# Causal-block skipping in the prompt attention's weight transposes, and a reworked expert-weight prefetch in the MoE stage

A Trainium2 kernel in raw Bass, reviewed for correctness before it was run.

## The reference

~~~python
import math, functools
import jax, jax.numpy as jnp
from jax import lax
import numpy as np
D_MODEL = 1024
BATCH = 1
SEQ = 1024
DEPTH = 1
DEC_BATCH = 8
DEC_SEQ = 1
PAST_LEN = 256
PAGE_SIZE = 128
N_HEADS = 8
HEAD_DIM = 64
V_DIM = 2 * HEAD_DIM
QK_WIDTH = N_HEADS * 2 * HEAD_DIM
ATTN_WIDTH = N_HEADS * V_DIM
ROPE_THETA = 10000.0
Q_BLOCK = 128
POOL_WINDOWS = (2, 4, 8, 16)
POOL_GROUPS = len(POOL_WINDOWS)
POOL_GROUP_DIM = 128
POOL_WIDTH = POOL_GROUPS * POOL_GROUP_DIM
POOL_OUT_DIM = D_MODEL // POOL_GROUPS
POOL_BUF = max(POOL_WINDOWS) - 1
N_BRANCHES = 2
IN_COLS = 2 * QK_WIDTH + ATTN_WIDTH + POOL_WIDTH + N_BRANCHES * D_MODEL
N_GROUPS = 4
EXPERTS_PER_GROUP = 4
N_EXPERTS = N_GROUPS * EXPERTS_PER_GROUP
TOP_K_IN_GROUP = 2
EXPERT_FF = D_MODEL // 4
LN_EPS = 1e-5
SUBLN_EPS = 1e-5
N_MOD = 6
kernel_name = "hybrid_pool_diffattn_hmoe_decode_step"
def layer_norm(x, g, b):
    xf = x.astype(jnp.float32)
    mu = jnp.mean(xf, axis=-1, keepdims=True)
    var = jnp.mean(jnp.square(xf - mu), axis=-1, keepdims=True)
    return ((xf - mu) * lax.rsqrt(var + LN_EPS) * g.astype(jnp.float32) + b.astype(jnp.float32)).astype(x.dtype)
def head_rmsnorm(o, g):
    of = o.astype(jnp.float32)
    y = of * lax.rsqrt(jnp.mean(jnp.square(of), axis=-1, keepdims=True) + SUBLN_EPS) * g.astype(jnp.float32)
    return y.astype(o.dtype)
def rope(x, pos):
    half = HEAD_DIM // 2
    inv = ROPE_THETA ** (-jnp.arange(half, dtype=jnp.float32) / half)
    ang = pos.astype(jnp.float32)[:, None] * inv[None, :]
    cos = jnp.cos(ang)[:, None, None, :]
    sin = jnp.sin(ang)[:, None, None, :]
    xf = x.astype(jnp.float32)
    x1, x2 = xf[..., :half], xf[..., half:]
    return jnp.concatenate([x1 * cos - x2 * sin, x2 * cos + x1 * sin], axis=-1).astype(x.dtype)
def diff_weights(scores, lam):
    p = jax.nn.softmax(scores, axis=-1)
    return p[:, :, 0] - lam * p[:, :, 1]
def attend_prompt(q, k, v, lam):
    b, s = q.shape[0], q.shape[1]
    nb = s // Q_BLOCK
    qb = q.reshape(b, nb, Q_BLOCK, N_HEADS, 2, HEAD_DIM).transpose(1, 0, 2, 3, 4, 5)
    k_pos = jnp.arange(s)
    scale = HEAD_DIM ** -0.5
    def one_block(args):
        i, q_i = args
        sc = jnp.einsum('bqhmd,bkhmd->bhmqk', q_i, k, preferred_element_type=jnp.float32) * scale
        q_pos = i * Q_BLOCK + jnp.arange(Q_BLOCK)
        mask = k_pos[None, :] <= q_pos[:, None]
        sc = jnp.where(mask, sc, -jnp.inf)
        w = diff_weights(sc, lam)
        return jnp.einsum('bhqk,bkhv->bqhv', w.astype(v.dtype), v)
    out = lax.map(one_block, (jnp.arange(nb), qb))
    return out.transpose(1, 0, 2, 3, 4).reshape(b, s, N_HEADS, V_DIM)
def attend_sample(q, k_new, v_new, lam, k_past, v_past):
    s1 = q.shape[1]
    p = k_past.shape[1]
    scale = HEAD_DIM ** -0.5
    sc_past = jnp.einsum('bqhmd,bkhmd->bhmqk', q, k_past, preferred_element_type=jnp.float32) * scale
    sc_new = jnp.einsum('bqhmd,bkhmd->bhmqk', q, k_new, preferred_element_type=jnp.float32) * scale
    causal = jnp.arange(s1)[None, :] <= jnp.arange(s1)[:, None]
    sc_new = jnp.where(causal, sc_new, -jnp.inf)
    w = diff_weights(jnp.concatenate([sc_past, sc_new], axis=-1), lam).astype(v_new.dtype)
    return (jnp.einsum('bhqk,bkhv->bqhv', w[..., :p], v_past)
            + jnp.einsum('bhqk,bkhv->bqhv', w[..., p:], v_new))
def pool_mixer(u_buf, u_new, start_pos, w_pool, pool_scale):
    bt, s = u_new.shape[0], u_new.shape[1]
    u_ext = jnp.concatenate([u_buf, u_new], axis=1)
    uf = u_ext.astype(jnp.float32)
    cs = jnp.concatenate([jnp.zeros((bt, 1, POOL_WIDTH), jnp.float32), jnp.cumsum(uf, axis=1)], axis=1)
    pos = start_pos + jnp.arange(s)
    outs = []
    for g, win in enumerate(POOL_WINDOWS):
        sl = slice(g * POOL_GROUP_DIM, (g + 1) * POOL_GROUP_DIM)
        top = cs[:, POOL_BUF + 1:POOL_BUF + 1 + s, sl]
        bot = cs[:, POOL_BUF + 1 - win:POOL_BUF + 1 - win + s, sl]
        cnt = jnp.minimum(win, pos + 1).astype(jnp.float32)[None, :, None]
        outs.append((top - bot) / cnt - uf[:, POOL_BUF:, sl])
    pooled = jnp.concatenate(outs, axis=-1).reshape(bt, s, POOL_GROUPS, POOL_GROUP_DIM).astype(u_new.dtype)
    mixed = jnp.einsum('bsgc,gcd->bsgd', pooled, w_pool).reshape(bt, s, D_MODEL) * pool_scale
    return mixed, u_ext[:, -POOL_BUF:]
def hier_moe(h, w_group, b_group, w_router, b_router, w_e_gate, w_e_up, w_e_down):
    bt, s, d = h.shape
    t = h.reshape(bt * s, d)
    n_tok = t.shape[0]
    g_logits = (t @ w_group + b_group).astype(jnp.float32)
    g_prob = jax.nn.softmax(g_logits, axis=-1)
    g_idx = jnp.argmax(g_logits, axis=-1)
    p_g = jnp.take_along_axis(g_prob, g_idx[:, None], axis=-1)
    e_logits = (t @ w_router + b_router).astype(jnp.float32).reshape(n_tok, N_GROUPS, EXPERTS_PER_GROUP)
    e_sel = jnp.take_along_axis(e_logits, g_idx[:, None, None], axis=1)[:, 0]
    top_v, top_i = lax.top_k(e_sel, TOP_K_IN_GROUP)
    top_w = jax.nn.softmax(top_v, axis=-1) * p_g
    within = jnp.sum(jax.nn.one_hot(top_i, EXPERTS_PER_GROUP, dtype=jnp.float32) * top_w[..., None], axis=1)
    combine = (jax.nn.one_hot(g_idx, N_GROUPS, dtype=jnp.float32)[:, :, None] * within[:, None, :])
    combine = combine.reshape(n_tok, N_EXPERTS).astype(h.dtype)
    hg = jnp.einsum('td,edf->tef', t, w_e_gate)
    hu = jnp.einsum('td,edf->tef', t, w_e_up)
    act = jax.nn.silu(hg) * hu * combine[:, :, None]
    return jnp.einsum('tef,efd->td', act, w_e_down).reshape(bt, s, d)
def decoder_layer(x, c, start_pos, attend, pool_buf, lam_init, alpha,
                  w_ada, b_ada, w_in, lambda_q1, lambda_k1, lambda_q2, lambda_k2, subln_g,
                  w_pool, pool_scale, w_out, ln1_g, ln1_b,
                  w_group, b_group, w_router, b_router, w_e_gate, w_e_up, w_e_down, ln2_g, ln2_b):
    bt, s = x.shape[0], x.shape[1]
    mod = (jax.nn.silu(c) @ w_ada + b_ada)[:, None, :]
    sh1, sc1, g1, sh2, sc2, g2 = jnp.split(mod, N_MOD, axis=-1)
    h = x * (1 + sc1) + sh1
    proj = h @ w_in
    q, k, v, u, gates = jnp.split(
        proj, [QK_WIDTH, 2 * QK_WIDTH, 2 * QK_WIDTH + ATTN_WIDTH, 2 * QK_WIDTH + ATTN_WIDTH + POOL_WIDTH], axis=-1)
    pos = start_pos + jnp.arange(s)
    q = rope(q.reshape(bt, s, N_HEADS, 2, HEAD_DIM), pos)
    k = rope(k.reshape(bt, s, N_HEADS, 2, HEAD_DIM), pos)
    v = v.reshape(bt, s, N_HEADS, V_DIM)
    lam = (jnp.exp(jnp.sum(lambda_q1.astype(jnp.float32) * lambda_k1.astype(jnp.float32)))
           - jnp.exp(jnp.sum(lambda_q2.astype(jnp.float32) * lambda_k2.astype(jnp.float32))) + lam_init)
    o = attend(q, k, v, lam)
    attn_out = (head_rmsnorm(o, subln_g) * (1.0 - lam_init)).reshape(bt, s, ATTN_WIDTH)
    pool_out, new_pool = pool_mixer(pool_buf, u, start_pos, w_pool, pool_scale)
    g_pool, g_attn = jnp.split(jax.nn.sigmoid(gates), N_BRANCHES, axis=-1)
    merged = g_pool * pool_out + g_attn * attn_out
    x = layer_norm(alpha * x + (1 + g1) * (merged @ w_out), ln1_g, ln1_b)
    h2 = x * (1 + sc2) + sh2
    x = layer_norm(alpha * x + (1 + g2) * hier_moe(h2, w_group, b_group, w_router, b_router,
                                                     w_e_gate, w_e_up, w_e_down), ln2_g, ln2_b)
    return x, k, v, new_pool
def setup_inputs(seed: int = 0) -> dict:
    key = jax.random.key(seed)
    ks = jax.random.split(key, 32)
    n_pages = PAST_LEN // PAGE_SIZE
    n_used = DEC_BATCH * n_pages
    n_phys = (n_used * 5) // 4
    beta = (8.0 * DEPTH) ** -0.25
    f32 = jnp.float32
    nrm = lambda k, shp, s: jax.random.normal(k, shp, f32) * s
    page_table = jax.random.permutation(ks[0], n_phys)[:n_used].reshape(DEC_BATCH, n_pages).astype(jnp.int32)
    return {
        "x_prompt": nrm(ks[1], (BATCH, SEQ, D_MODEL), 1.0),
        "x_sample": nrm(ks[2], (DEC_BATCH, DEC_SEQ, D_MODEL), 1.0),
        "cache_k": nrm(ks[3], (DEPTH, n_phys, PAGE_SIZE, N_HEADS, 2, HEAD_DIM), 1.0),
        "cache_v": nrm(ks[4], (DEPTH, n_phys, PAGE_SIZE, N_HEADS, V_DIM), 1.0),
        "state_pool": nrm(ks[5], (DEPTH, DEC_BATCH, POOL_BUF, POOL_WIDTH), 1.0),
        "page_table": page_table,
        "c_prompt": nrm(ks[6], (BATCH, D_MODEL), 1.0),
        "c_sample": nrm(ks[7], (DEC_BATCH, D_MODEL), 1.0),
        "w_ada": nrm(ks[8], (DEPTH, D_MODEL, N_MOD * D_MODEL), 0.25 * D_MODEL ** -0.5),
        "b_ada": nrm(ks[9], (DEPTH, N_MOD * D_MODEL), 0.01),
        "w_in": nrm(ks[10], (DEPTH, D_MODEL, IN_COLS), D_MODEL ** -0.5),
        "lambda_q1": nrm(ks[11], (DEPTH, HEAD_DIM), 0.1),
        "lambda_k1": nrm(ks[12], (DEPTH, HEAD_DIM), 0.1),
        "lambda_q2": nrm(ks[13], (DEPTH, HEAD_DIM), 0.1),
        "lambda_k2": nrm(ks[14], (DEPTH, HEAD_DIM), 0.1),
        "subln_g": 1.0 + nrm(ks[15], (DEPTH, V_DIM), 0.01),
        "w_pool": nrm(ks[16], (DEPTH, POOL_GROUPS, POOL_GROUP_DIM, POOL_OUT_DIM), POOL_GROUP_DIM ** -0.5),
        "pool_scale": 1.0 + nrm(ks[17], (DEPTH, D_MODEL), 0.01),
        "w_out": nrm(ks[18], (DEPTH, D_MODEL, D_MODEL), beta * D_MODEL ** -0.5),
        "ln1_g": 1.0 + nrm(ks[19], (DEPTH, D_MODEL), 0.01),
        "ln1_b": nrm(ks[20], (DEPTH, D_MODEL), 0.01),
        "w_group": nrm(ks[21], (DEPTH, D_MODEL, N_GROUPS), D_MODEL ** -0.5),
        "b_group": nrm(ks[22], (DEPTH, N_GROUPS), 0.01),
        "w_router": nrm(ks[23], (DEPTH, D_MODEL, N_EXPERTS), D_MODEL ** -0.5),
        "b_router": nrm(ks[24], (DEPTH, N_EXPERTS), 0.01),
        "w_e_gate": nrm(ks[25], (DEPTH, N_EXPERTS, D_MODEL, EXPERT_FF), D_MODEL ** -0.5),
        "w_e_up": nrm(ks[26], (DEPTH, N_EXPERTS, D_MODEL, EXPERT_FF), D_MODEL ** -0.5),
        "w_e_down": nrm(ks[27], (DEPTH, N_EXPERTS, EXPERT_FF, D_MODEL), beta * EXPERT_FF ** -0.5),
        "ln2_g": 1.0 + nrm(ks[28], (DEPTH, D_MODEL), 0.01),
        "ln2_b": nrm(ks[29], (DEPTH, D_MODEL), 0.01),
    }
def reference(x_prompt, x_sample, cache_k, cache_v, state_pool, page_table, c_prompt, c_sample,
              w_ada, b_ada, w_in, lambda_q1, lambda_k1, lambda_q2, lambda_k2, subln_g,
              w_pool, pool_scale, w_out, ln1_g, ln1_b,
              w_group, b_group, w_router, b_router, w_e_gate, w_e_up, w_e_down, ln2_g, ln2_b):
    alpha = (2.0 * DEPTH) ** 0.25
    db = x_sample.shape[0]
    past_len = page_table.shape[1] * PAGE_SIZE
    xp, xs = x_prompt, x_sample
    kp_rows, vp_rows, pool_p, ks_rows, vs_rows, pool_s = [], [], [], [], [], []
    for l in range(DEPTH):
        lam_init = 0.8 - 0.6 * math.exp(-0.3 * l)
        weights = (w_ada[l], b_ada[l], w_in[l], lambda_q1[l], lambda_k1[l], lambda_q2[l], lambda_k2[l], subln_g[l],
                   w_pool[l], pool_scale[l], w_out[l], ln1_g[l], ln1_b[l],
                   w_group[l], b_group[l], w_router[l], b_router[l], w_e_gate[l], w_e_up[l], w_e_down[l],
                   ln2_g[l], ln2_b[l])
        zero_buf = jnp.zeros((xp.shape[0], POOL_BUF, POOL_WIDTH), xp.dtype)
        xp, kp, vp, pp = decoder_layer(xp, c_prompt, 0, attend_prompt, zero_buf, lam_init, alpha, *weights)
        k_past = cache_k[l][page_table].reshape(db, past_len, N_HEADS, 2, HEAD_DIM)
        v_past = cache_v[l][page_table].reshape(db, past_len, N_HEADS, V_DIM)
        attend_s = functools.partial(attend_sample, k_past=k_past, v_past=v_past)
        xs, kn, vn, ps = decoder_layer(xs, c_sample, past_len, attend_s, state_pool[l], lam_init, alpha, *weights)
        kp_rows.append(kp); vp_rows.append(vp); pool_p.append(pp)
        ks_rows.append(kn); vs_rows.append(vn); pool_s.append(ps)
    return (xp, xs, jnp.stack(kp_rows), jnp.stack(vp_rows), jnp.stack(pool_p),
            jnp.stack(ks_rows), jnp.stack(vs_rows), jnp.stack(pool_s))
_drawn_inputs = setup_inputs
def setup_inputs(seed=0):
    import zlib
    import numpy as np
    out = dict(_drawn_inputs(seed))
    spreads = {}
    factors = {'b_ada': 3.198,
     'lambda_k1': 4.429,
     'lambda_q2': 4.554,
     'lambda_k2': 5.681,
     'subln_g': 49.837,
     'pool_scale': 41.386,
     'ln1_b': 4.178,
     'b_group': 5.252,
     'b_router': 22.522,
     'ln2_g': 29.679,
     'ln2_b': 32.011,
     'ln1_g': 3.95}
    for name, (base, spread) in spreads.items():
        noise = np.random.default_rng([zlib.crc32(name.encode()), seed]).standard_normal(out[name].shape)
        drawn = base * np.exp(spread * noise) if base else spread * noise
        out[name] = __import__('jax').numpy.asarray(drawn.astype(out[name].dtype))
    for name, factor in factors.items():
        out[name] = (out[name] * factor).astype(out[name].dtype)
    return out
~~~

## The kernel before

This version passed the check below.

Parts that the change does not touch are left out, as marked.

~~~python
from contextlib import ExitStack
import numpy as np
import concourse.bass as bass
from concourse import mybir
F32 = mybir.dt.float32
F32R = mybir.dt.float32r
BF16 = mybir.dt.bfloat16
I32 = mybir.dt.int32
U32 = mybir.dt.uint32
ALU = mybir.AluOpType
ACT = mybir.ActivationFunctionType
AX = mybir.AxisListType
P = 128
D = 1024
KC = D // P
SEQ = 1024
NS = 8
T = SEQ + NS
PIECE = T // 3
NT = SEQ // P
H = 8
HD = 64
SCALE = HD ** -0.5
PAGES = 2
PAST = PAGES * P
N_PHYS = 20
WIN = (2, 4, 8, 16)
BUF = 15
NG = 4
EPG = 4
NE = NG * EPG
FF = 256
ALPHA = 2.0 ** 0.25
LAM_INIT = 0.2
EPS = 1e-5
NMOD = 6
LANE = 32
EXPERT_LANES = P // LANE
STEPS = (2 * T + NE * (LANE - 1)) // LANE // EXPERT_LANES
SUBTILES = STEPS * EXPERT_LANES
SLOTS = STEPS * P
QC, KCOL, VC, UC, GPC, GAC = 0, 1024, 2048, 3072, 3584, 4608
BIG = 3.0e38
CONST_COLS = {}
# ... lines 45 to 49 left out
NCONST = _at
NHELD = CONST_COLS["row"][0]
def constants():
# ... lines 53 to 62 left out
    put("delta", np.tile(np.eye(NS).reshape(1, 64), (P, 1)))
# ... lines 64 to 121 left out
def _build(nc, ctx, I, O):
    def sb(name, shape, dt):
        return ctx.enter_context(nc.sbuf_tensor(name, shape, dt))
    def sem(name):
        return ctx.enter_context(nc.semaphore(name))
    def dram(name, shape, dt=F32):
        return nc.dram_tensor(name, shape, dt, kind="Internal").ap()
    NR = 29184
    NF = 22442
    at_r = (nc.sbuf_base + 31) // 32 * 32
    R = sb("R", [P, NR], F32R)
    E = nc.alloc_sbuf_tensor_at("E", [P, NR], F32, offset=at_r)
    F = sb("F", [P, NF], F32)
# ... lines 135 to 154 left out
    S = ctx.enter_context(nc.psum_tensor("S", [P, 2048], F32))
    T0 = ctx.enter_context(nc.psum_tensor("T0", [P, 512], F32))
    AB = ctx.enter_context(nc.psum_tensor("AB", [P, 1024], F32))
    OB = ctx.enter_context(nc.psum_tensor("OB", [P, 512], F32))
    TB = [T0, AB[:, 0:512]]
    PB = AB[:, 512:1024]
# ... lines 161 to 207 left out
    def apart(eng):
        eng.sem_inc(waits_apart, 1)
    v_chain, a_chain, p_chain = sem("vector_chain"), sem("scalar_chain"), sem("gpsimd_chain")
    f = Pool_(F, NF)
# ... lines 212 to 214 left out
    AW = 256
# ... lines 216 to 227 left out
    NADA = NMOD * D // AW
    EARLY = 8
    CHUNK = [0, 4, 1, 5, 2, 6, 3, 7] + list(range(EARLY, NADA))
    ABUF = [n % 3 for n in range(EARLY)] + [(n - EARLY) % 3 for n in range(EARLY, NADA)]
    LANES = 4
    LW = AW // LANES
# ... lines 234 to 303 left out
    KV = f.take(16 * P, 16, P)
    q32, k32, v32 = f.take(T), f.take(T), f.take(T)
    assert f.at - 3 * T >= ada_one + KC * AW // 2 - KC * P
    swp = [f.take(PIECE) for _ in range(2)]
    wraw2 = [f.take(KC * P, KC, P) for _ in range(2)]
    wraw = wraw2
    assert f_pool <= f.at - 2 * KC * P and f.at - KC * P <= NF - 1344
    kvso = f.take(P)
    vso, kso = kvso[0:NS, :], kvso[32:32 + NS, :]
    ps32 = f.take(PAST + 2)
    os32 = ps32[:, 0:P]
    W8 = f.take(128, 16, 8)
    Bd = sqr[:, 0:1024].rearrange("p (b f) -> p b f", b=8)
    r2 = Pool_(R, NR)
    r2.at = r_heads
    qhl = [r2.take(SEQ) for _ in range(2)]
    khl = [r2.take(SEQ) for _ in range(2)]
    vhl = [r2.take(SEQ, 8, P) for _ in range(2)]
    wt = [[r2.take(512, 2, 256) for _ in range(2)] for _ in range(2)]
    def ev(name, per, first=0):
        return Event(sem(name), per, first)
    s_ready, smax, exp_done, comb = ev("s_ready", 8), ev("smax", 8), ev("exp_done", 8), ev("comb", 8)
    t_ready, wt_hi, wt_lo, pv_done = ev("t_ready", 10), ev("wt_hi", 10), ev("wt_lo", 10), ev("pv_done", 10)
    o_copied = ev("o_copied", 4)
    kt_ready, kt_copied = ev("kt_ready", 5), ev("kt_copied", 5)
    qk_hi, qk_lo, v_hi, v_lo = ev("qk_hi", 1), ev("qk_lo", 1), ev("v_hi", 1), ev("v_lo", 1)
    bd_done, qbc_ready, sT_done, sT_ready = ev("bd_done", 1), ev("qbc_ready", 1), ev("sT_done", 1), ev("sT_ready", 1)
    smx_done, sexp_done, pn_done = ev("smx_done", 1), ev("sexp_done", 1), ev("pn_done", 1)
    qbc_used = ev("qbc_used", 2)
    pnT_ready, w8_done, os_ready, os_copied = ev("pnT_ready", 1), ev("w8_done", 1), ev("os_ready", 1), ev("os_copied", 1)
    osT_ready, osT_copied = ev("osT_ready", 1), ev("osT_copied", 1)
    sq_done, ms_ready, ln_done, rst_done = ev("sq_done", 1), ev("ms_ready", 3), ev("ln_done", 3), ev("rst_done", 1)
    gate0_used = ev("gate0_used", 3)
    merged = ev("merged", 1)
# ... lines 338 to 359 left out
    lane_sum, lane_sel = [at(7344 + P * i, P) for i in range(2)], at(7600, 20)
    lane_bank = [OB[:, 256 + P * i:256 + P * i + P] for i in range(2)]
    lanes_ready, lanes_copied = Again(pnT_ready.sem, H), Again(w8_done.sem, H)
    assert f.at <= NF - 704
# ... lines 364 to 367 left out
    WB = [AB[:, :], S[:, 0:1024], S[:, 1024:2048]]
    off3 = resum[:, 0:1]
    TABLES = 13
# ... lines 371 to 418 left out
    WEIGHTS = KC * 2 * FF + 2 * D
# ... lines 420 to 468 left out
    COLS = (QC, KCOL, VC, GPC, GAC)
    U_CHUNKS = 4
    N_CHUNKS = 5 * H
# ... lines 472 to 486 left out
    PBANK = (PB, TB[1])
    UBANK = (TB[1], TB[1], TB[1], Sb[0])
    POOLBANK = [(TB[0], OB, PB)[n % 3] for n in range(18)] + [(TB[0], OB)[n % 2] for n in range(18, 24)]
    def late_after(n):
        return [EARLY + 2 + n + (n > 5) + (n > 8) + e for e in range(2 if n in (5, 8) else 1)]
    SQBANK = (Sb[1], Sb[3], TB[0])
    SQLAST = (Sb[2], OB, TB[0])
    LAST = 9 + 15 * (H - 1)
    def chunk_split(eng, s):
        eng.wait_ge(w_hi.sem, U_CHUNKS + s + 1)
        eng.wait_ge(w_lo.sem, U_CHUNKS + s + 1)
    def raw_landed(s):
        return 16 * (U_CHUNKS // 2 + s // 2 + 1)
    def copied(eng, g):
        eng.wait_ge(piece_copied.sem, 3 * U_CHUNKS + g + 1)
    def ready(eng, g):
        eng.wait_ge(piece_ready.sem, 3 * U_CHUNKS + g + 1)
    def block_rows(h, i):
        return Wt[:, (8 * h + i) % 3, :]
    def group(n):
        p = (0, 1, 1, 2, 2, 2, 3, 3, 3, 3)[n]
        return p, n - p * (p + 1) // 2
    block = ctx.enter_context(nc.Block())
    @block.sync
    def _(sp):
        with nc.allow_non_contiguous_dma(reason="small tables by feature"):
            sp.dma_start(cst[:, :], I["cst"][:, 0:NHELD]).then_inc(ld_c, 16)
            sp.dma_start(crow[0:1, :], I["c_prompt"]).then_inc(ld_c, 16)
            sp.dma_start(crow[1:9, :], I["c_sample"]).then_inc(ld_c, 16)
            def mod_store(n):
                sp.dma_start(mod_d[:, CHUNK[n] * AW:(CHUNK[n] + 1) * AW], modrow[ABUF[n]][0:9, 0:AW]).then_inc(ada_st[ABUF[n]], 16)
            def ada(n):
                b, col = ABUF[n], CHUNK[n] * AW
                if ada_turn(n) > 1:
                    sp.wait_ge(ada_row, max(m for m in range(n) if ABUF[m] == b) + 1)
                if n >= EARLY + 3:
                    mod_store(n - 3)
                sp.dma_start(adaw[b], w_ada[:, :, col:col + AW]).then_inc(ld_ada[b], 16)
# ... lines 525 to 537 left out
            sp.dma_start(pt[:, :], I["page_table"].rearrange("b j -> (b j)").rearrange("(o n) -> o n", o=1)).then_inc(ld_small, 16)
            for m, name in enumerate(("lambda_q1", "lambda_k1", "lambda_q2", "lambda_k2")):
                sp.dma_start(lamv[:, m, :], I[name].to_broadcast([P, 64])).then_inc(ld_small, 16)
            def wchunk(col, b):
                sp.dma_start(wraw[b], w_in[:, :, bass.ds(col, P)]).then_inc(w_landed[b], 16)
            wchunk(UC, 0)
            ada(EARLY)
# ... lines 545 to 704 left out
            def load_gate_up(e, j, q):
                k = slice(4 * q, 4 * q + 4)
                sp.dma_start(gu[j][:, k, 0:FF], I["w_e_gate"][0, bass.ds(e, 1)].rearrange("a (k p) n -> p (a k) n", p=P)[:, k, :]).then_inc(gu_landed[j][q].sem, 16)
                sp.dma_start(gu[j][:, k, FF:2 * FF], I["w_e_up"][0, bass.ds(e, 1)].rearrange("a (k p) n -> p (a k) n", p=P)[:, k, :]).then_inc(gu_landed[j][q].sem, 16)
            def load_down(e, j):
                sp.dma_start(dn[j], I["w_e_down"][0, bass.ds(e, 1)].rearrange("a (k p) n -> p (a k) n", p=P)).then_inc(dn_landed[j].sem, 16)
            def expert(j, n):
                return sp.value_load(te[0:1, j * STEPS + n:j * STEPS + n + 1], min_val=0, max_val=NE - 1)
            sp.wait_ge(wout_ready, NT + 1)
            for q in range(2):
                load_gate_up(0, 0, q)
            load_down(0, 0)
            for b in range(3):
                sp.wait_ge(ada_st[b], 16 * ABUF[EARLY:].count(b))
            sp.wait_ge(u_st, 16 * 8)
            sp.wait_ge(kvs_st, 32 * H)
            for b in range(2):
                sp.wait_ge(x1_st[b], 16 * (5 if b == 0 else 4))
                sp.wait_ge(h2_st[b], 16 * (5 if b == 0 else 4))
            sp.wait_ge(te_ready, 1)
            first = [None] + [expert(j, 0) for j in range(1, EXPERT_LANES)]
            for q in range(2):
                for j in range(1, EXPERT_LANES):
                    load_gate_up(first[j], j, q)
            for j in range(1, EXPERT_LANES):
                load_down(first[j], j)
            stage_end(sp, 1)
            def next_gate_up(n, j, q):
                e, prior = expert(j, n), expert(j, n - 1)
                with sp.If(e != prior):
                    load_gate_up(e, j, q)
                with sp.Else():
                    sp.sem_inc(gu_landed[j][q].sem, 32)
            def next_down(n, j):
                e, prior = expert(j, n), expert(j, n - 1)
                with sp.If(e != prior):
                    load_down(e, j)
                with sp.Else():
                    sp.sem_inc(dn_landed[j].sem, 16)
            sp.dma_start(g2b, mod_d[0:1, 5 * D:6 * D].to_broadcast([P, D])).then_inc(tab5, 16)
            sp.dma_start(l2g, I["ln2_g"].to_broadcast([P, D])).then_inc(tab5, 16)
            sp.dma_start(l2b, I["ln2_b"].to_broadcast([P, D])).then_inc(tab5, 16)
            for n in range(1, STEPS + 1):
                for q in range(2):
                    if n < STEPS:
                        sp.wait_ge(gu_used, 2 * n - 1 + q)
                        for j in range(EXPERT_LANES):
                            next_gate_up(n, j, q)
                if n >= 2:
                    sp.wait_ge(dn_used, n - 1)
                    for j in range(EXPERT_LANES):
                        next_down(n - 1, j)
                if 8 <= n < 8 + NT:
                    t = n - 8
                    sp.dma_start(x5[t], x1_d[t * P:(t + 1) * P, :]).then_inc(x5_landed[t // 4].sem, 16)
                if n == 8 + NT:
                    sp.dma_start(x5[NT][0:NS, :], x1_d[SEQ:T, :]).then_inc(x5_landed[2].sem, 16)
            for b in range(2):
                sp.wait_ge(y_st[b], 16 * (STEPS // 2))
            stage_end(sp, 2)
            sp.dma_start(g2s[0:NS, :], mod_d[1:9, 5 * D:6 * D]).then_inc(tab5, 16)
            for t in range(NT + 1):
                out_ready.wait(sp, t + 1)
                sp.dma_start(y_p[t * P:(t + 1) * P, :] if t < NT else y_s, ya[t][0:P if t < NT else NS, :]).then_inc(out_st.sem, 16)
            out_st.wait(sp, 16 * (NT + 1))
    @block.tensor
    def _(pe):
        mm, tr = nc.tensor.matmul, nc.tensor.transpose
        def mm3(out, w, m, start=True, stop=True):
            mm(out, w[0], m[1], start=start, stop=False)
            mm(out, w[1], m[0], start=False, stop=False)
# ... lines 776 to 778 left out
        for k in range(KC):
            last = tr(TB[0][:, 9 * k:9 * k + 9], crow[0:9, k * P:(k + 1) * P], ident[0:9, 0:9])
        last.then_inc(cT_done, 1)
        pe.wait_ge(cT_copied, 1)
# ... lines 783 to 789 left out
        def modulation(n):
# ... lines 791 to 793 left out
            for q in range(2):
                last = tr(OB[:, 9 * q:9 * q + 9], modrow[n % 3][0:9, q * P:(q + 1) * P], ident[0:9, 0:9])
            last.then_inc(modT_done, 1)
        def x_columns(q):
            for m in range(4 * q, 4 * q + 4):
# ... lines 799 to 802 left out
                for t in range(4):
                    last = tr(TB[m % 2][:, t * P:(t + 1) * P], xr[:, 4 * (m % 2) + t, (m // 2) * P:(m // 2 + 1) * P], ident)
                last.then_inc(xT_done, 1)
        for n in range(EARLY):
# ... lines 807 to 846 left out
        def turn_u(g):
# ... lines 848 to 850 left out
            tr(UBANK[g][0:BUF, 0:P], ubuf[g % 2][:, 16 + SEQ - BUF:16 + SEQ], ident)
            tr(UBANK[g][0:NS, P:2 * P], ubuf[g % 2][:, 16 + SEQ:16 + T], ident).then_inc(uT_ready, 1)
        def pooling(g):
            pe.wait_ge(pool_split, 2 * (g + 1))
# ... lines 855 to 889 left out
        def kv_rows(h, n):
# ... lines 891 to 896 left out
            if n < 4:
                rows = (k32, v32)[n // 2]
                for t in range(4):
                    last = tr(bank[:, t * P:(t + 1) * P], rows[:, (4 * (n % 2) + t) * P:(4 * (n % 2) + t + 1) * P], ident)
            else:
                tr(bank[0:NS, 0:P], k32[:, SEQ:T], ident)
                last = tr(bank[0:NS, P:2 * P], v32[:, SEQ:T], ident)
            last.then_inc(kt_ready.sem, 1)
        def scores(h, i):
            if i:
                exp_done.wait(pe, h, i - 1)
            else:
                qk_hi.wait(pe, h, 0)
                qk_lo.wait(pe, h, 0)
                if h:
                    exp_done.wait(pe, h - 1, 7)
            if i == 4 and h:
                ln_done.wait(pe, h - 1, 1)
            L = (i + 1) * P
            for a in range(0, L, 512):
                n = min(512, L - a)
                for x, y in ((0, 1), (1, 0), (0, 0)):
                    for m in range(2):
                        half = slice(HD * m, HD * m + HD)
                        mm(S[:, m * SEQ + a:m * SEQ + a + n], qhl[x][half, i * P:(i + 1) * P], khl[y][half, a:a + n],
                           start=(x == 0 and y == 1), stop=(x == 0 and y == 0), skip_group_check=True)
            for m in range(2):
                last = mm(S[:, m * SEQ + i * P:m * SEQ + L], identb[:, :], maskb[:, :], start=False, stop=True, skip_group_check=True)
            last.then_inc(s_ready.sem, 1)
        def turn(h, n):
            p, g = group(n)
            if g == 0:
                comb.wait(pe, h, 2 * p + 1)
            if n == 1 and h:
                ln_done.wait(pe, h - 1, 2)
            if n == 0:
                if h:
                    wt_lo.wait(pe, h - 1, 9)
            elif n == 3:
                sexp_done.wait(pe, h, 0)
            elif n == 5:
                w8_done.wait(pe, h, 0)
            elif n == 6:
                osT_copied.wait(pe, h, 0)
            else:
                wt_lo.wait(pe, h, n - 1)
            for j in range(2):
                for t in range(2):
                    last = tr(TB[0][:, (2 * j + t) * P:(2 * j + t + 1) * P],
                              block_rows(h, 2 * p + t)[:, (2 * g + j) * P:(2 * g + j + 1) * P], ident)
            last.then_inc(t_ready.sem, 1)
        def product(h, n):
            p, g = group(n)
            if n == 0:
                v_lo.wait(pe, h, 0)
                if h:
                    o_copied.wait(pe, h - 1, 3)
            elif g == 0:
                o_copied.wait(pe, h, p - 1)
            wt_lo.wait(pe, h, n)
            for j in range(2):
                last = mm3(OB[:, 0:256], [v[:, 2 * g + j, :] for v in vhl], [w[:, j, :] for w in wt[n % 2]],
                           start=(g == 0 and j == 0), stop=(g == p and j == 1))
            last.then_inc(pv_done.sem, 1)
        def queries(h):
            kt_copied.wait(pe, h, 4)
            bd_done.wait(pe, h, 0)
            for b in range(2):
                last = mm(Sb[1 + 2 * b], ones, Bd[:, 4 * b:4 * b + 4, :], start=True, stop=True)
            last.then_inc(qbc_ready.sem, 1)
        def squares(h):
            sq_done.wait(pe, h, 0)
            if h < H - 1:
                qbc_used.wait(pe, h + 1, 1)
                wt_lo.wait(pe, h + 1, 0)
            else:
                wt_lo.wait(pe, h, 9)
                o_copied.wait(pe, h, 3)
                exp_done.wait(pe, h, 7)
            for c in range(3):
                mm((SQBANK if h < H - 1 else SQLAST)[c][:, 0:PIECE], ones, sqr[:, c * PIECE:(c + 1) * PIECE], start=True, stop=True).then_inc(ms_ready.sem, 1)
        def page_rows(h):
            sT_done.wait(pe, h, 0)
            wt_lo.wait(pe, h, 2)
            for j in range(2):
                tr(TB[0][0:16, j * P:(j + 1) * P], sT[:, j, :], ident)
            mm(TB[0][0:16, PAST:PAST + 1], sE[:, :, :], ones[:, 0:1], start=True, stop=True).then_inc(sT_ready.sem, 1)
        def page_columns(h):
            pn_done.wait(pe, h, 0)
            wt_lo.wait(pe, h, 4)
            for j in range(2):
                tr(TB[0][:, j * 16:j * 16 + 16], ps32[0:16, j * P:(j + 1) * P], ident[0:16, 0:16])
            mm(TB[0][0:NS, 32:33], const("sel")[0:16, :], ps32[0:16, PAST:PAST + 1], start=True, stop=True).then_inc(pnT_ready.sem, 1)
        def page_values(h):
            w8_done.wait(pe, h, 0)
            wt_lo.wait(pe, h, 5)
            pe.wait_ge(v_landed, (h + 1) * 256)
            mm(TB[0][0:NS, 0:P], dgw[0:NS, :], vso, start=True, stop=False, skip_group_check=True)
            for r in range(4):
                for j in range(4):
                    last = mm(TB[0][32 * j:32 * j + NS, 0:P], W8[:, 4 * r + j, :], KV[:, 4 * r + j, :],
                              start=(r == 0 and j > 0), stop=(r == 3), skip_group_check=True)
            last.then_inc(os_ready.sem, 1)
        def sample_columns(h):
# ... lines 1001 to 1156 left out
        def logits(n):
            t, rows = at3(n)
            lanes_copied.wait(pe, n + 1)
            mm(OB[0:rows, 20 * t:20 * t + 20], lane_sum[n % 2][:, 0:rows], lane_sel, start=True, stop=True, skip_group_check=True).then_inc(rl_ready, 1)
        ta, tb = (lambda n: turn_rows3(n, 0, T0)), (lambda n: turn_rows3(n, 1, T0))
        pe.wait_ge(tab_landed, 16 * TABLES)
        BETWEEN = {4: ((), (lambda: ta(0),), (), (lambda: tb(0),)),
# ... lines 1164 to 1186 left out
        pe.wait_ge(tec_done, 1)
        mm(PB[0:1, 64:64 + SUBTILES], tec[0:SUBTILES, :], ident[0:SUBTILES, 0:SUBTILES], start=True, stop=True).then_inc(teT_ready, 1)
        for c in range(2):
            pe.wait_ge(onehots, c + 1)
# ... lines 1191 to 1204 left out
        def gate_up(n):
# ... lines 1206 to 1208 left out
            for q in range(2):
                pe.wait_ge(xT_done_, 2 * n + q + 1)
                for j in range(EXPERT_LANES):
                    gu_landed[j][q].wait(pe, 32 * (n + 1))
                for k in range(4 * q, 4 * q + 4):
                    for j in range(EXPERT_LANES):
# ... lines 1215 to 1224 left out
        def down(n):
            pe.wait_ge(avT_done, n + 1)
            for j in range(EXPERT_LANES):
                dn_landed[j].wait(pe, 16 * (n + 1))
            if n:
                pe.wait_ge(y_copied, n)
            for q in range(2):
                for c in range(2):
                    for j in range(EXPERT_LANES):
                        rows = slice(LANE * j, LANE * j + LANE)
                        last = mm(Sb[2 + q][rows, :], aT[:, c, rows], dn[j][:, c, 512 * q:512 * q + 512],
                                  start=(c == 0), stop=(c == 1), skip_group_check=True)
            last.then_inc(dn_used, 1)
        turn_rows(0)
        for n in range(STEPS):
# ... lines 1240 to 1273 left out
    def _(act):
        A = Chain(act, a_chain)
# ... lines 1276 to 1340 left out
        def take(g):
# ... lines 1342 to 1354 left out
            if n < 9:
                act_((q32, k32, v32)[n // 3][:, cols], bank).then_inc(piece_copied.sem, 1)
            elif n < 12:
                turn = 3 * h + n - 9
# ... lines 1359 to 1363 left out
                elif turn >= 2:
                    act.wait_ge(gate0_used.sem, turn - 1)
                act_(gate0[turn % 2] if h < H - 1 else q32[:, cols], bank, ACT.Tanh, scale=0.5).then_inc(piece_copied.sem, 1)
            else:
                act_((gate1 if h < H - 1 else k32)[:, cols], bank, ACT.Tanh, scale=0.5).then_inc(piece_copied.sem, 1)
            if g % 3 == 2 and g // 3 + 2 < N_CHUNKS and g != 8:
                split(g // 3 + 2)
        def rows(h, n):
            kt_ready.wait(act, h, n)
            if n == 0 and h:
                act.wait_ge(kout_st, h * 16)
                act.wait_ge(vout_st, h * 16)
                act.wait_ge(kvs_st, h * 32)
                v_lo.wait(act, h - 1, 0)
                os_ready.wait(act, h - 1, 0)
            if n == 0 and h == 0:
                for b in range(3):
                    act.wait_ge(ada_st[b], 16 * ABUF[EARLY:].count(b))
# ... lines 1382 to 1393 left out
        def operands_v(h):
            if h:
                pv_done.wait(act, h - 1, 9)
            kt_copied.wait(act, h, 3)
            act_(vhl[0], vt32).then_inc(v_hi.sem, 1)
        def exps(h, i):
            L = (i + 1) * P
            smax.wait(act, h, i)
            if i or h:
                comb.wait(act, h, i - 1)
            act_(Pr[:, 0, 0:L], S[:, 0:L], ACT.Exp, bias=nmax[:, 0:1], accum_out=esum[:, 0:1])
            act_(Pr[:, 1, 0:L], S[:, SEQ:SEQ + L], ACT.Exp, bias=nmax[:, 1:2], accum_out=esum[:, 1:2]).then_inc(exp_done.sem, 1)
        def weights(h, n):
            t_ready.wait(act, h, n)
            if n >= 2 or h:
                pv_done.wait(act, h, n - 2)
            act_(wt[n % 2][0], TB[0][:, :].rearrange("p (a b) -> p a b", a=2)).then_inc(wt_hi.sem, 1)
        def outputs(h, p):
            pv_done.wait(act, h, (p + 1) * (p + 2) // 2 - 1)
            if p == 0 and h:
                merged.wait(act, h - 1, 0)
            act_(O32[:, 256 * p:256 * p + 256], OB[:, 0:256]).then_inc(o_copied.sem, 1)
        def squares(h):
            o_copied.wait(act, h, 3)
            osT_copied.wait(act, h, 0)
            if h < H - 1:
                qbc_ready.wait(act, h + 1, 0)
            act_(sqr, O32, ACT.Square).then_inc(sq_done.sem, 1)
        def inverse_rms(h):
            for c in range(3):
                ms_ready.wait(act, h, c)
                act_(sqr[:, c * PIECE:(c + 1) * PIECE], (SQBANK if h < H - 1 else SQLAST)[c][:, 0:PIECE], ACT.Ln, scale=1.0 / P, bias=const("eps")).then_inc(ln_done.sem, 1)
# ... lines 1426 to 1690 left out
        def silu4(n):
            act.wait_ge(gu_used, 2 * n + 2)
            if n:
                act.wait_ge(av_done, n)
            act_(silu, Sb[n % 2][:, 0:FF], ACT.Silu).then_inc(silu_ok, 1)
        def rows_out(n):
            b = n % 2
            act.wait_ge(dn_used, n + 1)
            if n == 0:
                act.wait_ge(ws_copied, 1)
            if n >= 2:
                act.wait_ge(y_st[b], 16 * (n // 2))
            act_(yv[b], S[:, 1024:2048], ACT.Copy, scale=wslot[:, n:n + 1]).then_inc(y_copied, 1)
            act.wait_ge(y_copied, n + 1)
            act.dma_start(y_d[n * P:(n + 1) * P, :], yv[b]).then_inc(y_st[b], 16)
        for n in range(STEPS):
            silu4(n)
            if n:
                rows_out(n - 1)
        rows_out(STEPS - 1)
        stage_end(act, 2)
        def total(t):
            rows = P if t < NT else NS
            sum5.wait(act, t + 1)
            act_(x5[t][0:rows, :], WB[t % 3][0:rows, :], ACT.Identity, accum_out=total5[t % 3][0:rows, :]).then_inc(total_done.sem, 1)
        def squared(t):
            rows = P if t < NT else NS
            mean_done.wait(act, t + 1)
            act_(WB[t % 3][0:rows, :], WB[t % 3][0:rows, :], ACT.Square, bias=nmean5[t % 3][0:rows, :], accum_out=square5[t % 3][0:rows, :]).then_inc(square_done.sem, 1)
            square_done.wait(act, t + 1)
            act_(rstd5[t % 3][0:rows, :], square5[t % 3][0:rows, :], ACT.Sqrt, scale=1.0 / D, bias=const("eps")[0:rows, :]).then_inc(std5.sem, 1)
        act_(rstd5[0], const("eps"), ACT.Sqrt)
        total(0)
        for t in range(1, NT + 1):
            squared(t - 1)
# ... lines 1726 to 1728 left out
    def _(dve):
        V = Chain(dve, v_chain)
        TT, TS, STT = nc.vector.tensor_tensor, nc.vector.tensor_scalar, nc.vector.scalar_tensor_tensor
# ... lines 1732 to 1742 left out
        V(nc.vector.tensor_copy(maskb[:, :], const("mask")))
        V(nc.vector.tensor_copy(identb[:, :], ident))
        V(nc.vector.tensor_copy(trib[:, :], const("tri")))
        V(nc.vector.tensor_copy(onesb[:, :], ones))
# ... lines 1747 to 1817 left out
        def rope(g):
            h, n = kind(g)
            turn = 6 * h + n
            cols = slice((n % 3) * PIECE, (n % 3 + 1) * PIECE)
            rows, other = (q32, k32)[n // 3][:, cols], swp[turn % 2]
            dve.wait_ge(swap_landed[turn % 2], 64 * (turn // 2 + 1))
            V(TT(rows, rows, cosT[:, cols], ALU.mult))
            V(TT(other, other, sinT[:, cols], ALU.mult))
            TT(rows, rows, other, ALU.add).then_inc(piece_rope.sem, 1)
        def operands_qk(h):
# ... lines 1828 to 1830 left out
            qk_hi.wait(dve, h, 0)
            V(STT(out=qhl[1], in0=q32[:, 0:SEQ], scalar=SCALE, in1=qhl[0].bitcast(F32), op0=ALU.mult, op1=ALU.subtract))
            TT(khl[1], k32[:, 0:SEQ], khl[0].bitcast(F32), ALU.subtract).then_inc(qk_lo.sem, 1)
        def operands_v(h):
            v_hi.wait(dve, h, 0)
            TT(vhl[1], vt32, vhl[0].bitcast(F32), ALU.subtract).then_inc(v_lo.sem, 1)
        def sample_queries(h):
            if h == 0:
# ... lines 1839 to 1841 left out
                V(nc.vector.memset(os32, 0.0))
            TT(Bd, ident.rearrange("p (o f) -> p o f", o=1).to_broadcast([P, 8, P]),
               qs.rearrange("p (b o) -> p b o", o=1).to_broadcast([P, 8, P]), ALU.mult).then_inc(bd_done.sem, 1)
        def maxima(h, i):
            L = (i + 1) * P
            s_ready.wait(dve, h, i)
            if i < 4:
                nc.vector.tensor_reduce(nmax[:, 0:1], S[:, 0:L], AX.X, ALU.max, negate=True)
                nc.vector.tensor_reduce(nmax[:, 1:2], S[:, SEQ:SEQ + L], AX.X, ALU.max, negate=True).then_inc(smax.sem, 1)
            else:
                nc.vector.tensor_reduce(nmax, S[:, :].rearrange("p (m n) -> p m n", m=2)[:, :, 0:L], AX.X, ALU.max, negate=True).then_inc(smax.sem, 1)
        def combine(h, i):
            L = (i + 1) * P
            exp_done.wait(dve, h, i)
            V(nc.vector.reciprocal(resum, esum))
            V(TT(resum[:, 1:2], resum[:, 1:2], neglam, ALU.mult))
            rows = block_rows(h, i)
            if 8 * h + i >= 3:
                old, j = divmod(8 * h + i - 3, 8)
                p = j // 2
                t_ready.wait(dve, old, (p + 1) * (p + 2) // 2 - 1)
            if i % 2 == 0:
                V(nc.vector.memset(rows[:, L:L + P], 0.0))
            w = rows[:, 0:L]
            V(TS(w, Pr[:, 0, 0:L], resum[:, 0:1], None, ALU.mult))
            STT(out=w, in0=Pr[:, 1, 0:L], scalar=resum[:, 1:2], in1=w, op0=ALU.mult, op1=ALU.add).then_inc(comb.sem, 1)
        def weights(h, n):
            wt_hi.wait(dve, h, n)
            TT(wt[n % 2][1], TB[0][:, :].rearrange("p (a b) -> p a b", a=2), wt[n % 2][0].bitcast(F32), ALU.subtract).then_inc(wt_lo.sem, 1)
        def page_products(h):
            qbc_ready.wait(dve, h, 0)
            dve.wait_ge(k_landed, (h + 1) * 256)
            for q in range(2):
                kv = KV[:, 8 * q:8 * q + 8, :].rearrange("p (b j) f -> p b j f", j=2)
                qb = Sb[1 + 2 * q].rearrange("p (b o f) -> p b o f", b=4, o=1).to_broadcast([P, 4, 2, P])
                TT(kv, kv, qb, ALU.mult).then_inc(qbc_used.sem, 1)
        def page_scores(h):
            qbc_used.wait(dve, h, 1)
            for j in range(PAGES):
                V(rsum(sT[:, j, :].rearrange("p (b m) -> p b m", m=2),
                       KV.rearrange("p (b j) (m d) -> p b j m d", j=2, m=2)[:, :, j]))
            V(TT(qs, qs, ks, ALU.mult))
            TT(sE, qs.rearrange("p (b o) -> p b o", o=1).to_broadcast([P, 8, 2]),
               const("half").rearrange("p (o m) -> p o m", o=1).to_broadcast([P, 8, 2]), ALU.mult).then_inc(sT_done.sem, 1)
# ... lines 1886 to 1894 left out
        def page_columns(h):
            pnT_ready.wait(dve, h, 0)
            V(rsum(wsum.rearrange("p j b -> p (j b)"), TB[0][:, 0:32].rearrange("p (n m) -> p n m", m=2)))
            V(TT(W8.rearrange("p (b j) c -> p b j c", j=2),
                 const("delta").rearrange("p (b o c) -> p b o c", b=8, o=1).to_broadcast([P, 8, 2, 8]),
                 wsum.rearrange("p j (b o) -> p b j o", o=1).to_broadcast([P, 8, 2, 8]), ALU.mult))
            TS(dgw[0:NS, :], ident[0:NS, 0:NS], TB[0][0:NS, 32:33], None, ALU.mult).then_inc(w8_done.sem, 1)
        def pool_gate(h, k):
            turn = 3 * h + k
            copied(dve, 9 + 15 * h + (k if h == H - 1 else 9 + k))
            if k == 0:
                dve.wait_ge(poolc_landed, (h + 1) * 16)
            cols = slice(k * PIECE, (k + 1) * PIECE)
            STT(out=poolc[:, cols], in0=gate0[turn % 2] if h < H - 1 else q32[:, cols], scalar=1.0, in1=poolc[:, cols], op0=ALU.add, op1=ALU.mult).then_inc(gate0_used.sem, 1)
        def merge(h):
            copied(dve, 9 + 15 * h + (5 if h == H - 1 else 14))
# ... lines 1911 to 1931 left out
        def w_out_lo(k):
            dve.wait_ge(wo_hi, k + 1)
            TT(wo[1][:, k, :], wo32[k % 5], wo[0][:, k, :].bitcast(F32), ALU.subtract).then_inc(wo_lo, 1)
        def merged_lo(n):
            b, rows, heads = n % 3, at3(n)[1], 7 if n < 4 else 8
# ... lines 1937 to 1939 left out
        def last_lo(n):
            t, rows = at3(n)
            mb_hi.wait(dve, n + 1)
            TT(mhl[n % 3][1][:, 7, 0:rows], poolc[:, t * P:t * P + rows], mhl[n % 3][0][:, 7, 0:rows].bitcast(F32), ALU.subtract).then_inc(mb_lo.sem, 1)
        def ropes(h, i):
            for g in step_pieces(h, i):
                if kind(g)[1] < 6:
                    rope(g)
        def chunk_lo(h, i):
            for g in step_pieces(h, i):
                c = g // 3 + 2
                if g % 3 == 2 and c < N_CHUNKS:
# ... lines 1952 to 1954 left out
                    dve.wait_ge(w_hi.sem, U_CHUNKS + c + 1)
                    TT(whl[c % 2][1], wraw2[c % 2], whl[c % 2][0].bitcast(F32), ALU.subtract).then_inc(w_lo.sem, 1)
        for g in range(6):
            rope(g)
# ... lines 1959 to 2186 left out
        def act4(n):
            dve.wait_ge(avT_ready, n + 1)
            if n:
                dve.wait_ge(dn_used, n)
            nc.vector.tensor_copy(aT, PB[:, 0:FF].rearrange("p (a b) -> p a b", a=2)).then_inc(avT_done, 1)
        rows4(0)
# ... lines 2193 to 2202 left out
        stage_end(dve, 2)
        TS(aident, ident, ALPHA, None, ALU.mult).then_inc(unit5.sem, 1)
        dve.wait_ge(tab5, 48)
        V(TS(g2b, g2b, 1.0, None, ALU.add))
# ... lines 2207 to 2240 left out
    def _(pool):
        def w_rest(g):
            pool.wait_ge(w_landed[g % 2], 16 * (g // 2 + 1))
            w_hi.wait_first(pool, g)
            nc.gpsimd.tensor_tensor(whl[g % 2][1], wraw[g % 2], whl[g % 2][0].bitcast(F32), ALU.subtract).then_inc(w_lo.sem, 1)
        for m in range(16):
            cols = slice(512 * (m % 2), 512 * (m % 2) + 512)
            pool.wait_ge(h_hi, m + 1)
            nc.gpsimd.tensor_tensor(hT[1][:, m // 2, cols], h32[m % 2], hT[0][:, m // 2, cols].bitcast(F32), ALU.subtract).then_inc(h_lo, 1)
            if m == 11:
                w_rest(0)
# ... lines 2252 to 2258 left out
        def chunk_rest(c):
            pool.wait_ge(w_landed[c % 2], raw_landed(c))
            pool.wait_ge(w_hi.sem, U_CHUNKS + c + 1)
            nc.gpsimd.tensor_tensor(whl[c % 2][1], wraw2[c % 2], whl[c % 2][0].bitcast(F32), ALU.subtract).then_inc(w_lo.sem, 1)
        late(EARLY)
        late(EARLY + 1)
# ... lines 2265 to 2274 left out
        def gather(n):
            if n >= 2:
                pool.wait_ge(xgT_ready, 2 * n - 2)
            nc.gpsimd.indirect_dma_start(
                out=xg[n % 2], out_offset=None, in_=h2_d,
                in_offset=bass.IndirectOffsetOnAxis(ap=idxs[:, n:n + 1], axis=0)).then_inc(xg_landed[n % 2], 16)
        pool.wait_ge(h2T_ready, 18)
        for b in range(2):
# ... lines 2283 to 2289 left out
        def gather5(t, c, dst, **kw):
            rows = P if t < NT else NS
            nc.gpsimd.indirect_dma_start(
                out=dst[0:rows, :], out_offset=None, in_=y_d,
                in_offset=bass.IndirectOffsetOnAxis(ap=slot[c][0:rows, t:t + 1], axis=0), **kw).then_inc(y5_landed[t].sem, 16)
        for t in range(4):
            gather5(t, 0, ya[t])
# ... lines 2297 to 2304 left out
INS = ["x_prompt", "x_sample", "cache_k", "cache_v", "state_pool", "page_table", "c_prompt", "c_sample",
# ... lines 2306 to 2308 left out
OUTS = [(1, SEQ, D), (NS, 1, D), (1, 1, SEQ, H, 2, HD), (1, 1, SEQ, H, P), (1, 1, BUF, 512),
        (1, NS, 1, H, 2, HD), (1, NS, 1, H, P), (1, NS, BUF, 512)]
def kernel(**inputs):
# ... lines 2312 to 2316 left out
    for name in INS + ["cst", "rope"]:
        a = np.ascontiguousarray(cst if name == "cst" else rope if name == "rope" else inputs[name])
        arrays[f"in_{name}"] = a
        ins[name] = nc.dram_tensor(f"in_{name}", a.shape, mybir.dt.from_np(a.dtype), kind="ExternalInput").ap()
    outs = [nc.dram_tensor(f"out_{i}", shape, F32, kind="ExternalOutput").ap() for i, shape in enumerate(OUTS)]
# ... lines 2322 to 2325 left out
~~~

## The change

The change removes work on key blocks that the causal mask makes zero. On a diagonal group, three weight blocks are transposed, split and multiplied instead of four, and the zero fill in `combine` goes away. In the MoE stage each step reads the four lanes' expert numbers once and takes a short path when none has changed. The loads of `w_e_down` move from the sync queue to the scalar queue, behind the step that frees the buffer, and the loads of `x5` start three steps earlier.

~~~diff
--- before.py
+++ after.py
@@ -318,9 +318,9 @@
     r2.at = r_heads
     qhl = [r2.take(SEQ) for _ in range(2)]
     khl = [r2.take(SEQ) for _ in range(2)]
     vhl = [r2.take(SEQ, 8, P) for _ in range(2)]
-    wt = [[r2.take(512, 2, 256) for _ in range(2)] for _ in range(2)]
+    wt = [[r2.take(512) for _ in range(2)] for _ in range(2)]
     def ev(name, per, first=0):
         return Event(sem(name), per, first)
     s_ready, smax, exp_done, comb = ev("s_ready", 8), ev("smax", 8), ev("exp_done", 8), ev("comb", 8)
     t_ready, wt_hi, wt_lo, pv_done = ev("t_ready", 10), ev("wt_hi", 10), ev("wt_lo", 10), ev("pv_done", 10)
@@ -505,8 +505,11 @@
         return Wt[:, (8 * h + i) % 3, :]
     def group(n):
         p = (0, 1, 1, 2, 2, 2, 3, 3, 3, 3)[n]
         return p, n - p * (p + 1) // 2
+    def turned(n):
+        p, g = group(n)
+        return 3 * P if g == p else 4 * P
     block = ctx.enter_context(nc.Block())
     @block.sync
     def _(sp):
         with nc.allow_non_contiguous_dma(reason="small tables by feature"):
@@ -728,37 +731,32 @@
                     load_gate_up(first[j], j, q)
             for j in range(1, EXPERT_LANES):
                 load_down(first[j], j)
             stage_end(sp, 1)
-            def next_gate_up(n, j, q):
-                e, prior = expert(j, n), expert(j, n - 1)
+            def next_gate_up(e, prior, j, q):
                 with sp.If(e != prior):
                     load_gate_up(e, j, q)
                 with sp.Else():
                     sp.sem_inc(gu_landed[j][q].sem, 32)
-            def next_down(n, j):
-                e, prior = expert(j, n), expert(j, n - 1)
-                with sp.If(e != prior):
-                    load_down(e, j)
-                with sp.Else():
-                    sp.sem_inc(dn_landed[j].sem, 16)
             sp.dma_start(g2b, mod_d[0:1, 5 * D:6 * D].to_broadcast([P, D])).then_inc(tab5, 16)
             sp.dma_start(l2g, I["ln2_g"].to_broadcast([P, D])).then_inc(tab5, 16)
             sp.dma_start(l2b, I["ln2_b"].to_broadcast([P, D])).then_inc(tab5, 16)
-            for n in range(1, STEPS + 1):
-                for q in range(2):
-                    if n < STEPS:
+            of = [expert(j, 0) for j in range(EXPERT_LANES)]
+            for n in range(1, STEPS):
+                before, of = of, [expert(j, n) for j in range(EXPERT_LANES)]
+                with sp.If(of[0] + of[1] + of[2] + of[3] != before[0] + before[1] + before[2] + before[3]):
+                    for q in range(2):
                         sp.wait_ge(gu_used, 2 * n - 1 + q)
                         for j in range(EXPERT_LANES):
-                            next_gate_up(n, j, q)
-                if n >= 2:
-                    sp.wait_ge(dn_used, n - 1)
+                            next_gate_up(of[j], before[j], j, q)
+                with sp.Else():
                     for j in range(EXPERT_LANES):
-                        next_down(n - 1, j)
-                if 8 <= n < 8 + NT:
-                    t = n - 8
+                        for q in range(2):
+                            sp.sem_inc(gu_landed[j][q].sem, 32)
+                if 5 <= n < 5 + NT:
+                    t = n - 5
                     sp.dma_start(x5[t], x1_d[t * P:(t + 1) * P, :]).then_inc(x5_landed[t // 4].sem, 16)
-                if n == 8 + NT:
+                if n == 5 + NT:
                     sp.dma_start(x5[NT][0:NS, :], x1_d[SEQ:T, :]).then_inc(x5_landed[2].sem, 16)
             for b in range(2):
                 sp.wait_ge(y_st[b], 16 * (STEPS // 2))
             stage_end(sp, 2)
@@ -939,12 +937,12 @@
             elif n == 6:
                 osT_copied.wait(pe, h, 0)
             else:
                 wt_lo.wait(pe, h, n - 1)
-            for j in range(2):
-                for t in range(2):
-                    last = tr(TB[0][:, (2 * j + t) * P:(2 * j + t + 1) * P],
-                              block_rows(h, 2 * p + t)[:, (2 * g + j) * P:(2 * g + j + 1) * P], ident)
+            below = ((0, 0), (0, 1), (1, 1)) if g == p else ((0, 0), (0, 1), (1, 0), (1, 1))
+            for place, (j, t) in enumerate(below):
+                last = tr(TB[0][:, place * P:(place + 1) * P],
+                          block_rows(h, 2 * p + t)[:, (2 * g + j) * P:(2 * g + j + 1) * P], ident)
             last.then_inc(t_ready.sem, 1)
         def product(h, n):
             p, g = group(n)
             if n == 0:
@@ -954,9 +952,10 @@
             elif g == 0:
                 o_copied.wait(pe, h, p - 1)
             wt_lo.wait(pe, h, n)
             for j in range(2):
-                last = mm3(OB[:, 0:256], [v[:, 2 * g + j, :] for v in vhl], [w[:, j, :] for w in wt[n % 2]],
+                skip = P if g == p and j == 1 else 0
+                last = mm3(OB[:, skip:256], [v[:, 2 * g + j, :] for v in vhl], [w[:, 256 * j:256 * j + 256 - skip] for w in wt[n % 2]],
                            start=(g == 0 and j == 0), stop=(g == p and j == 1))
             last.then_inc(pv_done.sem, 1)
         def queries(h):
             kt_copied.wait(pe, h, 4)
@@ -1406,9 +1405,9 @@
         def weights(h, n):
             t_ready.wait(act, h, n)
             if n >= 2 or h:
                 pv_done.wait(act, h, n - 2)
-            act_(wt[n % 2][0], TB[0][:, :].rearrange("p (a b) -> p a b", a=2)).then_inc(wt_hi.sem, 1)
+            act_(wt[n % 2][0][:, 0:turned(n)], TB[0][:, 0:turned(n)]).then_inc(wt_hi.sem, 1)
         def outputs(h, p):
             pv_done.wait(act, h, (p + 1) * (p + 2) // 2 - 1)
             if p == 0 and h:
                 merged.wait(act, h - 1, 0)
@@ -1702,12 +1701,27 @@
                 act.wait_ge(y_st[b], 16 * (n // 2))
             act_(yv[b], S[:, 1024:2048], ACT.Copy, scale=wslot[:, n:n + 1]).then_inc(y_copied, 1)
             act.wait_ge(y_copied, n + 1)
             act.dma_start(y_d[n * P:(n + 1) * P, :], yv[b]).then_inc(y_st[b], 16)
+        def expert(j, n):
+            return act.value_load(te[0:1, j * STEPS + n:j * STEPS + n + 1], min_val=0, max_val=NE - 1)
+        def next_down(e, prior, j):
+            with act.If(e != prior):
+                act.dma_start(dn[j], I["w_e_down"][0, bass.ds(e, 1)].rearrange("a (k p) n -> p (a k) n", p=P)).then_inc(dn_landed[j].sem, 16)
+            with act.Else():
+                act.sem_inc(dn_landed[j].sem, 16)
+        of = [expert(j, 0) for j in range(EXPERT_LANES)]
         for n in range(STEPS):
             silu4(n)
             if n:
+                before, of = of, [expert(j, n) for j in range(EXPERT_LANES)]
                 rows_out(n - 1)
+                with act.If(of[0] + of[1] + of[2] + of[3] != before[0] + before[1] + before[2] + before[3]):
+                    for j in range(EXPERT_LANES):
+                        next_down(of[j], before[j], j)
+                with act.Else():
+                    for j in range(EXPERT_LANES):
+                        act.sem_inc(dn_landed[j].sem, 16)
         rows_out(STEPS - 1)
         stage_end(act, 2)
         def total(t):
             rows = P if t < NT else NS
@@ -1859,16 +1873,15 @@
             if 8 * h + i >= 3:
                 old, j = divmod(8 * h + i - 3, 8)
                 p = j // 2
                 t_ready.wait(dve, old, (p + 1) * (p + 2) // 2 - 1)
-            if i % 2 == 0:
-                V(nc.vector.memset(rows[:, L:L + P], 0.0))
             w = rows[:, 0:L]
             V(TS(w, Pr[:, 0, 0:L], resum[:, 0:1], None, ALU.mult))
             STT(out=w, in0=Pr[:, 1, 0:L], scalar=resum[:, 1:2], in1=w, op0=ALU.mult, op1=ALU.add).then_inc(comb.sem, 1)
         def weights(h, n):
             wt_hi.wait(dve, h, n)
-            TT(wt[n % 2][1], TB[0][:, :].rearrange("p (a b) -> p a b", a=2), wt[n % 2][0].bitcast(F32), ALU.subtract).then_inc(wt_lo.sem, 1)
+            cols = slice(0, turned(n))
+            TT(wt[n % 2][1][:, cols], TB[0][:, cols], wt[n % 2][0][:, cols].bitcast(F32), ALU.subtract).then_inc(wt_lo.sem, 1)
         def page_products(h):
             qbc_ready.wait(dve, h, 0)
             dve.wait_ge(k_landed, (h + 1) * 256)
             for q in range(2):
~~~

## The check

The check is the build for the chip, then a run in the instruction-level simulator with its race detector on. The run must end, and the outputs must be finite and agree with the reference within bounds. The ways it can end:

A. it passes
B. a data race: two accesses to the same memory (SBUF, PSUM or DRAM) that nothing orders, a PSUM bank conflict among them
C. a semaphore race: a wait that different increments can meet, or an increment or clear that is not ordered with a wait and can change what the wait sees
D. deadlock or hang: instructions wait on each other for ever, whether the build finds the cycle, the simulator stops, or the run times out
E. NaN or inf turns up in an output or on the way
F. wrong values: finite, but they differ from the reference by more than the check allows
G. a read of memory that was never written or still holds another tile's data, or an access out of bounds
H. the build refuses the kernel: no space, an operand or instruction that the hardware rules do not allow, or a check of the builder such as low-precision accumulation
I. the chip stops the program with an error

## The review, before the run

**MoE gate/up prefetch on SP (highest risk).** `gu[j]` is written by SP DMAs that add 2×16 to `gu_landed[j][q].sem`. PE reads it after `gu_landed[j][q].wait(pe, 32 * (n + 1))`, and frees it through `gu_used`.

In the old loop, SP executed `sp.wait_ge(gu_used, 2 * n - 1 + q)` before either branch. Even the plain `sp.sem_inc(..., 32)` for step n therefore came after PE had passed its wait for step n-1. The new code keeps that wait only inside `sp.If(of[0] + ... != before[0] + ...)`. The outer `Else` adds 32 to all eight semaphores with no wait.

Numbers: at step n lane j changes expert. Its count is 32n, and SP issues two 512 KiB DMAs for each half. SP does not wait for them to land. It goes on to step n+1, where no lane changes, and adds 32 at once. The count is now 32(n+1) with the DMAs still in flight.

PE's wait for step n asks for exactly 32(n+1). Either the DMAs' 16+16 or SP's 32 can meet it. If SP's increment meets it, PE multiplies with weights that are still being overwritten. Step 1 has the same hole against the initial loads, since SP never waits for those to land before `stage_end(sp, 1)`.

Is this path taken? `STEPS` is 2560/32/4 = 20. Lane j walks subtiles 20j to 20j+19, ordered by expert. The 80 subtiles hold at most 15 changes of expert, so the 19 comparisons include steps with no change, very likely right after a step with one. Comparing sums is itself sound, because each lane's expert number does not fall as n rises.

**Down weights on ACT.** `next_down` for step n follows `rows_out(n-1)`, which waits for `dn_used >= n`. PE has then passed its wait for 16n and finished reading `dn`. Both the DMA and the bare increment are ordered behind that wait, in either branch. The total is one initial load plus 19 steps, 20×16. ACT's next wait needs `gate_up(n+1)`, and what `down(n)` needs from ACT all comes before that wait, so no cycle appears. ACT's reads of `te` rely on the stage barrier, which SP enters after `te_ready`; the ACT side of that barrier is not shown.

**`x5` loads.** They now run at n = 5..13, inside 1..19, with the same counts. They can start earlier still when waits are skipped. `g2b` and its neighbours are already loaded there after the same barrier, so separate space is likely.

**Attention transposes.** For g == p the places are (j0,t0), (j0,t1), (j1,t1). `product` uses columns 0:256 for j=0 and 256:384 for j=1, the latter into `OB[:, 128:256]`, which is t=1. This is right. The dropped block is key tile 2p+1 against query tile 2p, fully masked. For g < p every block read lies below L, so removing the memset exposes no unwritten columns. ACT and DVE both stop at `turned(n)`, so stale column block 3 of `T0` is not read. The event counts (10 per head) are unchanged.

**PSUM group.** The first j=0 matmul starts on columns 0:256 and sets their bits; j=1 accumulates on 128:256 only. The values are right. The closing `stop` covers half the columns without `skip_group_check`, a small risk if the builder follows groups by exact extent.

**Build.** `act.value_load`, `act.If` and a dynamic DMA on ACT mirror what SP already does. Eight expert numbers are live at once, plus the sums; this is a small register risk.

**Least trust:** SP's outer `Else`. The increment for step n+1 is unordered with the DMA increments that PE's wait for step n is meant to count. The detector should name the semaphore first; the overlapping access to `gu` is the consequence.

A 6%, B 20%, C 61%, D 3%, E 1%, F 3%, G 2%, H 4%, I 0%

Forecast: C.

## The result

The version failed with a semaphore race.

~~~text
SemaphoreRace: PE (I-12249) waits for semaphore $154 smax >= 96, which can be met by SP (I-1677) (incremented it to 80), SP (I-1678) (incremented it to 96) and also by SP (I-1948) (incremented it to 128), SP (I-2100) (incremented it to 160): on hardware the wait may pass after either.
~~~

## The repair

A later version passed the same check. Against the failing version:

~~~diff
--- before.py
+++ after.py
@@ -743,20 +743,21 @@
             of = [expert(j, 0) for j in range(EXPERT_LANES)]
             for n in range(1, STEPS):
                 before, of = of, [expert(j, n) for j in range(EXPERT_LANES)]
                 with sp.If(of[0] + of[1] + of[2] + of[3] != before[0] + before[1] + before[2] + before[3]):
                     for q in range(2):
                         sp.wait_ge(gu_used, 2 * n - 1 + q)
                         for j in range(EXPERT_LANES):
                             next_gate_up(of[j], before[j], j, q)
                 with sp.Else():
-                    for j in range(EXPERT_LANES):
-                        for q in range(2):
+                    for q in range(2):
+                        sp.wait_ge(gu_used, 2 * n - 1 + q)
+                        for j in range(EXPERT_LANES):
                             sp.sem_inc(gu_landed[j][q].sem, 32)
                 if 5 <= n < 5 + NT:
                     t = n - 5
                     sp.dma_start(x5[t], x1_d[t * P:(t + 1) * P, :]).then_inc(x5_landed[t // 4].sem, 16)
                 if n == 5 + NT:
                     sp.dma_start(x5[NT][0:NS, :], x1_d[SEQ:T, :]).then_inc(x5_landed[2].sem, 16)
             for b in range(2):
                 sp.wait_ge(y_st[b], 16 * (STEPS // 2))
             stage_end(sp, 2)
~~~

## Why

**The fault.** The new prefetch loop on SP sends a step in which no lane changes expert down a branch that waits for nothing:

`with sp.Else():` / `for j in range(EXPERT_LANES):` / `for q in range(2):` / `sp.sem_inc(gu_landed[j][q].sem, 32)`

The old loop ran `sp.wait_ge(gu_used, 2 * n - 1 + q)` for both halves of every step from 1 to `STEPS - 1`, before it chose between loading and adding 32. The new code keeps that wait only inside the outer `If`.

The wait did two jobs. It kept a load from overwriting weights still in use, and it kept the credit for step n from arriving before PE had passed its wait for step n-1. An unchanged step needs no protection for its buffer, but it still needs the second job.

**The message.** The waiter is PE, on the semaphore created as `smax`. SP raised it by 16 and 16, to 80 and 96, and then by 32 and 32, to 128 and 160. Two increments of 16 are the gate and up DMAs of one `load_gate_up`; an increment of 32 is a bare `sem_inc`. So one of the `gu_landed` entries reuses the `smax` semaphore.

PE's wait for 96 should be met by the DMA pair alone. Nothing makes either increment of 32 come after that wait has passed. SP does not wait for its DMAs to land, so it can add 32 while they are in flight. The count then reaches the target early: 64 + 32 is also 96.

An increment of 32 in the inner `Else` of `next_gate_up` sits behind the `gu_used` wait. The two that the tool names must therefore come from the outer `Else`.

**Which step.** `maxima` raises `smax` once for each of 8 row blocks in each of 8 heads, 64 in all. If `gu_landed` starts from there, as `Again(pnT_ready.sem, H)` does for another reused semaphore, 96 is 64 + 32, step 0's wait. The DMA pair is then the first load of that lane and half, and 128 and 160 belong to steps 1 and 2. The definition of `gu_landed` is among the lines left out, so this fits the numbers but is not proved. A count starting from zero would make it step 2's wait, with the same fault.

**The repair.** The added line is `sp.wait_ge(gu_used, 2 * n - 1 + q)` in the outer `Else`; the two `for` lines swap so that each half has its own wait. `gu_used` rises twice per step, as `act.wait_ge(gu_used, 2 * n + 2)` shows, so 2n-1+q means that PE has finished half q of step n-1. PE waits on all four lanes for that half before using them, so it has already passed the wait for 32n on that semaphore.

Each wait can then be met only by its own step's increments. This cures the fault: the missing order is now in the program.

The repair touches nothing else. The three-block transposes, the shorter `OB` product, the removed memset, the down loads on ACT and the earlier `x5` loads stand as they were in the version that passed, so they did not cause this failure. ACT's own bare increments are safe because `rows_out(n-1)` comes first and waits for `dn_used`.

**Not settled.** The message names this race alone. Whether any matmul in this run actually read weights that had not landed is not shown.

## On a chip

Yes, it could do harm: the early increment can release PE's wait while the gate/up DMAs are still writing `gu`, so the matmuls would use stale or half-loaded weights with no error. This rests on the code and on the Trainium skill's page "DMA: Bandwidth & Descriptors", which reports stale reads observed on trn2 when a later DMA's increments fill the count on a shared semaphore. Whether the timing would expose it was not run.

## The review in hindsight

The review was right, in letter and in cause. What decided it was comparing where the `gu_used` wait stood before and after. It saw that the plain increment of 32 used to come after PE's previous wait, and that "The outer `Else` adds 32 to all eight semaphores with no wait." It then put numbers on it: PE's target of 32(n+1) can be met by 16+16 or by 32.

It also argued that the path is taken: if the subtiles run in order of expert, which the printed lines do not show, at most 15 changes of expert cannot fill 19 comparisons. It ranked the semaphore race above the data race that would follow from it.

Its main example was a changed step followed by an unchanged one. The tool's counts fit its second remark better, "Step 1 has the same hole against the initial loads". That is a difference of emphasis and not a flaw. Its small doubts about the accumulation group and the registers did not come true: the repaired version leaves both places alone and passes.

## What to carry to other kernels

When a fast path skips a load and only raises the load's semaphore, check that the bare increment keeps every wait the load had. While an earlier load's increments can still be in flight, it must not run before the consumer has passed its previous wait on that semaphore, even when no buffer is overwritten. When a wait moves into one branch of a conditional, go through the other branch and ask which increments can now arrive a step early. Add them to DMA increments still in flight: if two different sets reach the same target, the wait no longer proves that the load has landed.
